# A change to a kernel

A Trainium2 kernel in Tile for eight cores. Each change is traced through the code before it is run; then its result is given, and at the end why.

## The inputs

From the reference program:

~~~python
D_MODEL = 1024
BATCH = 1
SEQ = 1024
DEPTH = 1
D_MIX = D_MODEL
D_A = D_MIX // 2
D_B = D_MIX - D_A
HEAD_DIM = 64
N_GROUPS_A = D_A // HEAD_DIM
N_GROUPS_B = D_B // HEAD_DIM
K_SHORT = 3
K_CONFORMER = 31
K_FFN = 3
D_FF = 2816
D_IN = 3 * D_A + 2 * D_B
RMS_EPS = 1e-6
LN_EPS = 1e-5
kernel_name = "hybrid_shortconv_conformer_convffn_block"
_drawn_inputs = setup_float32
def setup_float32(seed: int = 0) -> dict:
    key = jax.random.key(0)
    ks = jax.random.split(key, 16)
    f32 = jnp.float32
    def nrm(k, shape, scale):
        return jax.random.normal(k, shape, f32) * scale
    return {
        "x": jax.random.normal(ks[0], (BATCH, SEQ, D_MODEL), f32),
        "norm_mix_g": 1.0 + nrm(ks[1], (DEPTH, D_MODEL), 0.05),
        "w_in": nrm(ks[2], (DEPTH, D_MODEL, D_IN), D_MODEL ** -0.5),
        "conv_a_w": nrm(ks[3], (DEPTH, K_SHORT, D_A), K_SHORT ** -0.5),
        "conv_b_w": nrm(ks[4], (DEPTH, K_CONFORMER, D_B), K_CONFORMER ** -0.5),
        "conv_b_b": nrm(ks[5], (DEPTH, D_B), 0.02),
        "ln_b_g": 1.0 + nrm(ks[6], (DEPTH, D_B), 0.05),
        "ln_b_b": nrm(ks[7], (DEPTH, D_B), 0.02),
        "w_out": nrm(ks[8], (DEPTH, D_MIX, D_MODEL), D_MIX ** -0.5),
        "norm_ffn_g": 1.0 + nrm(ks[9], (DEPTH, D_MODEL), 0.05),
        "w_gate": nrm(ks[10], (DEPTH, D_MODEL, D_FF), D_MODEL ** -0.5),
        "w_up": nrm(ks[11], (DEPTH, D_MODEL, D_FF), D_MODEL ** -0.5),
        "conv_ffn_w": nrm(ks[12], (DEPTH, K_FFN, D_FF), K_FFN ** -0.5),
        "w_down": nrm(ks[13], (DEPTH, D_FF, D_MODEL), D_FF ** -0.5),
        "norm_final_g": 1.0 + nrm(ks[14], (D_MODEL,), 0.05),
    }
def setup_float32(seed=0):
    import zlib
    import numpy as np
    out = dict(_drawn_inputs(seed))
    spreads = {}
    factors = {'conv_b_b': 4.19, 'ln_b_b': 7.642}
    for name, (base, spread) in spreads.items():
        noise = np.random.default_rng([zlib.crc32(name.encode()), seed]).standard_normal(out[name].shape)
        drawn = base * np.exp(spread * noise) if base else spread * noise
        out[name] = __import__('jax').numpy.asarray(drawn.astype(out[name].dtype))
    for name, factor in factors.items():
        out[name] = (out[name] * factor).astype(out[name].dtype)
    return out
def setup_inputs():
    return {k: jnp.asarray(v).astype(jnp.bfloat16) for k, v in setup_float32(0).items()}
~~~

## The kernel

This version passes the check below. Lines that stand in the diff are not repeated here, as marked.

~~~python
import concourse.bass as bass
from concourse import mybir
from concourse.libnrt import (
    TRN2_NUM_CORES_PER_NODE as NODE,
    PhysicalAddress,
    get_dma_mask_from_physical,
    logical_to_physical_core_id,
)
from concourse.kernels.custom_comms.operand import DstId, remote_transfer
BF = mybir.dt.bfloat16
F32 = mybir.dt.float32
ACT = mybir.ActivationFunctionType
ALU = mybir.AluOpType
S, D, DFF = 1024, 1024, 2816
HALO = 16
NT = 288
XP = 96
# ... lines 18 to 23 stand in the diff
        "conv_b_w": (None, None, "hbm"),
        "conv_b_b": (None, "hbm"),
        "w_gate": (None, None, "hbm"),
        "w_up": (None, None, "hbm"),
        "conv_ffn_w": (None, None, "hbm"),
        "w_down": (None, "hbm", None),
    }
def _phys(arm, r):
    lg = arm.logical - arm.logical % 8 + r
    return logical_to_physical_core_id(lg, arm.node_id_4 & 1, trn_type="TRN2")
def _split_engines(src, dsts, per):
    taken, masks = 0, []
    for d in dsts:
        free = get_dma_mask_from_physical(src, d) & ~taken
        mine = [e for e in range(16) if free >> e & 1][:per]
        assert len(mine) == per
        m = sum(1 << e for e in mine)
        taken |= m
        masks.append(m)
    return masks
def kernel(tc, ins, outs):
# ... lines 45 to 50 stand in the diff
        tc.tile_pool(name="wts", bufs=1) as wts,
        tc.tile_pool(name="act", bufs=1) as act,
# ... lines 53 to 58 stand in the diff
        xt = [act.tile([XP, D], BF, name=f"xt{j}") for j in range(3)]
        xo = act.tile([65, 2, D], BF, name="xo")
        wi = {s: wts.tile([128, KD, 256], BF, name=f"wi{s}") for s in range(5)}
        wo = wts.tile([128, 8, D], BF, name="wo")
        FC = [(0, 4), (4, 8), (8, 11)]
# ... lines 64 to 88 stand in the diff
        V.memset(onb[:], 1.0)
        onl = cst.tile([128, 128], BF, name="onl")
# ... lines 91 to 245 stand in the diff
                A.activation(th[:], gt[:], ACT.Tanh, scale=0.5)
                pv_ = proj(SEG_V, i)
                vr = wrk2.tile([128, NT], BF, name="vr")
                V.scalar_tensor_tensor(vr[:], pv_[:], 0.5, R[:], ALU.mult, ALU.mult)
                u = act.tile([128, NT + 4], BF, name=f"u{i}")
# ... lines 251 to 266 stand in the diff
                        PE.matmul(pu[32 * s:32 * s + 32, :], idb[:, 32 * g:32 * g + 32], U[i][:, s:s + NW],
                                  start=True, stop=True, tile_position=(0, 32 * s), skip_group_check=True)
                    if g % 2 == 0:
# ... lines 270 to 335 stand in the diff
                return XM[dt // 3][:, dt % 3, :]
            for dt in range(8):
# ... lines 338 to 367 stand in the diff
                    (m,) = _split_engines(me, [pp], 16)
# ... lines 369 to 447 stand in the diff
~~~

## The check

Each version is built for the chip and then run in the instruction-level simulator with its race detector on. The run must end, and the outputs must be finite and agree with the reference within bounds. A version can fail by a data race, a semaphore race, a deadlock, NaN or inf, wrong values, a read of memory that it has not written, or a refusal by the build. The simulator fills memory that was never written with NaN and refuses most reads of bytes that still belong to an earlier tile. Tile gives a tile its slot at its first write; tiles of one tag take their slots in the order in which the code first writes them, while other ready work may be reordered; a deadlock over slots is found when the kernel is built. The race detector takes semaphore waits and drains, with what follows from them, as order. Queue order serves between TensorE's matmuls and transposes, except in the row-tile case below; on another engine it does not order a compute instruction's write after an earlier compute instruction's read, whatever the distance. It also counts as data races, when nothing orders them, two engines on one PSUM bank and 32-partition quadrant, reads included; two matmuls from different row tiles of one tiling mode into one bank and quadrant; and two Pool instructions in which different Q7 cores both read or both write the same 16 partitions, the cores being counted from each operand's start partition. A wait on an engine's compute instruction covers its earlier compute instructions. Most reads of SBUF or PSUM bytes last written under another tensor's name are refused, padding included.

## Change 1, to the kernel above

~~~diff
--- before.py
+++ after.py
@@ -18,6 +18,7 @@
 NB = 130
 NF = 11
 KD = D // 128
+DQ = D // 4
 def input_shard_spec():
     return {
         "conv_a_w": (None, None, "hbm"),
@@ -45,6 +46,7 @@
     nc = tc.nc
     out = outs[0]
     PE, V, A, G, SP = nc.tensor, nc.vector, nc.scalar, nc.gpsimd, nc.sync
+    ET = mybir.EngineType
     I = {k: v for k, v in ins.items()}
     with (
         tc.tile_pool(name="cst", bufs=1) as cst,
@@ -53,6 +55,7 @@
         tc.tile_pool(name="wrk", bufs=3) as wrk,
         tc.tile_pool(name="wrk2", bufs=2) as wrk2,
         tc.psum_pool(name="psb", bufs=8) as psb,
+        tc.manual_schedule(engines={ET.SP, ET.PE, ET.Pool}),
     ):
         def bank(shape, dt=F32):
             return psb.tile(shape, dt, name="bank", tag="bank")
@@ -64,25 +67,25 @@
         wg = [wts.tile([128, KD, (b - a) * 128], BF, name=f"wg{a}") for a, b in FC]
         wu = [wts.tile([128, KD, (b - a) * 128], BF, name=f"wu{a}") for a, b in FC]
         wd = [wts.tile([128, (b - a), D], BF, name=f"wd{a}") for a, b in FC]
-        NV = 65
-        vrow = cst.tile([NV, 128], BF, name="vrow")
+        NVA, NVB = 16, 49
+        vrA = cst.tile([NVA, 128], BF, name="vrA")
+        vrB = cst.tile([NVB, 128], BF, name="vrB")
         cw = cst.tile([32, 256], BF, name="cw")
-        gfin = cst.tile([128, D], BF, name="gfin")
+        gfin = cst.tile([128, DQ], BF, name="gfin")
         mask = cst.tile([128, NB], F32, name="mask")
         zero_d = nc.inline_tensor(__import__("numpy").zeros((128, 1), dtype="float32"), name="zcol")
         A.preload_act_table_set("silu_and_others")
+        wz = cst.tile([128, 512], BF, name="wz")
+        V.memset(wz[:], 0.0)
         V.memset(xt[0][0:HALO, :], 0.0)
         V.memset(xt[2][64:XP, :], 0.0)
-        V.memset(xo[0:1, 0, :], 0.0)
-        V.memset(xo[64:65, 1, :], 0.0)
-        V.memset(cw[:], 0.0)
-        V.memset(mask[:], 1.0)
         idf = cst.tile([128, 128], F32, name="idf")
         G.memset(idf[:], 1.0)
         G.affine_select(out=idf[:], in_=idf[:], pattern=[[-1, 128]], compare_op=ALU.is_equal,
                         fill=0.0, base=0, channel_multiplier=1)
         idb = cst.tile([128, 128], BF, name="idb")
         V.tensor_copy(idb[:], idf[:])
+        V.memset(cw[:], 0.0)
         onf = cst.tile([128, 128], F32, name="onf")
         V.memset(onf[:], 1.0)
         onb = cst.tile([128, 128], BF, name="onb")
@@ -91,155 +94,130 @@
         V.memset(onl[:], 1.0 / 512)
         nhalf = cst.tile([128, 4], F32, name="nhalf")
         V.memset(nhalf[:], -0.5)
+        epl = cst.tile([1, 65], F32, name="epl")
+        V.memset(epl[:], 512 * 1e-5)
+        V.memset(mask[:], 1.0)
         w_in = I["w_in"][0].rearrange("(k p) (s h c) -> s h p k c", p=128, s=5, h=2)
-        w_out = I["w_out"][0].rearrange("(ab h j p) d -> ab h p j d", ab=2, h=2, j=2, p=128)
+        w_out = I["w_out"][0].rearrange("(b j p) d -> b p j d", b=4, p=128)
         x = I["x"][0]
         SEG_H, SEG_BG, SEG_CG, SEG_V, SEG_G = range(5)
-        def rows(vec, n):
-            return vec.rearrange("(o n) -> o n", n=n)
-        off = {}
-        o = 0
-        def vload(name, src, n):
-            nonlocal o
-            A.dma_start(out=vrow[o:o + n, :], in_=src)
-            off[name] = o
-            o += n
-        vload("gm", rows(I["norm_mix_g"][0], 128), 8)
-        vload("gf", rows(I["norm_ffn_g"][0], 128), 8)
-        for t in range(3):
-            vload(f"ca{t}", rows(I["conv_a_w"][0][t], 128), 2)
-        vload("cbb", rows(I["conv_b_b"][0], 128), 2)
-        for t in range(3):
-            vload(f"cf{t}", rows(I["conv_ffn_w"][0][t], 128), NF)
+        for arm in tc.SwitchCoreId([ET.SP], n=NODE):
+            r = arm.logical % 8
+            base = 256 * (r // 2) - HALO
+            for j in (1, 0, 2):
+                lo, hi = base + XP * j, base + XP * (j + 1)
+                a, b = max(lo, 0), min(hi, S)
+                SP.dma_start(out=xt[j][a - lo:b - lo, :], in_=x[a:b, :])
+        def rows(vec):
+            return vec.rearrange("(o n) -> o n", n=128)
+        def rows2(mat):
+            return mat.rearrange("t (o n) -> (t o) n", n=128)
+        A.dma_start(out=vrA[0:8, :], in_=rows(I["norm_mix_g"][0]))
         A.dma_start(out=cw[0:31, :], in_=I["conv_b_w"][0])
-        off["lg"], off["lb"] = o, o + 4
-        with tc.manual_schedule(engines={mybir.EngineType.SP}):
-            for arm in tc.SwitchCoreId([mybir.EngineType.SP], n=NODE):
-                r = arm.logical % 8
-                q, h = r // 2, r % 2
-                base = 256 * q - HALO
-                for j in range(3):
-                    lo, hi = base + XP * j, base + XP * (j + 1)
-                    a, b = max(lo, 0), min(hi, S)
-                    SP.dma_start(out=xt[j][a - lo:b - lo, :], in_=x[a:b, :])
-                lg = I["ln_b_g"][0].rearrange("(h j p) -> h j p", h=2, p=128)
-                lb = I["ln_b_b"][0].rearrange("(h j p) -> h j p", h=2, p=128)
-                for hh in range(2):
-                    src = h if hh == 0 else 1 - h
-                    SP.dma_start(out=vrow[off["lg"] + 2 * hh:off["lg"] + 2 * hh + 2, :], in_=lg[src])
-                    SP.dma_start(out=vrow[off["lb"] + 2 * hh:off["lb"] + 2 * hh + 2, :], in_=lb[src])
-                for s in (SEG_G, SEG_V, SEG_CG, SEG_H, SEG_BG):
-                    SP.dma_start(out=wi[s][:], in_=w_in[s, h])
-                b0 = 256 * q + 128 * h - 1
-                for a in range(2):
-                    lo = b0 + 65 * a
-                    c, d = max(lo, 0), min(lo + 65, S)
-                    SP.dma_start(out=xo[c - lo:d - lo, a, :], in_=x[c:d, :])
-                if r == 0:
-                    SP.dma_start(out=mask[:, 0:1], in_=zero_d[:])
-                if r == 7:
-                    SP.dma_start(out=mask[:, NB - 1:NB], in_=zero_d[:])
-                for ab in range(2):
-                    for hh in range(2):
-                        src = h if hh == 0 else 1 - h
-                        SP.dma_start(out=wo[:, ab * 4 + hh * 2:ab * 4 + hh * 2 + 2, :], in_=w_out[ab, src])
-            wgs = I["w_gate"][0].rearrange("(k p) c -> p k c", p=128)
-            wus = I["w_up"][0].rearrange("(k p) c -> p k c", p=128)
-            wds = I["w_down"][0].rearrange("(f p) d -> p f d", p=128)
-            for c, (a, b) in enumerate(FC):
-                SP.dma_start(out=wg[c][:], in_=wgs[:, :, a * 128:b * 128])
-                SP.dma_start(out=wu[c][:], in_=wus[:, :, a * 128:b * 128])
-            for c, (a, b) in enumerate(FC):
-                SP.dma_start(out=wd[c][:], in_=wds[:, a:b, :])
-            SP.dma_start(out=gfin[:], in_=I["norm_final_g"][:].partition_broadcast(128))
+        A.dma_start(out=vrA[8:14, :], in_=rows2(I["conv_a_w"][0]))
+        A.dma_start(out=vrA[14:16, :], in_=rows(I["conv_b_b"][0]))
+        for arm in tc.SwitchCoreId([ET.SP], n=NODE):
+            r = arm.logical % 8
+            q, h = r // 2, r % 2
+            for s in (SEG_G, SEG_V, SEG_H, SEG_CG, SEG_BG):
+                SP.dma_start(out=wi[s][:], in_=w_in[s, h])
+            b0 = 256 * q + 128 * h - 1
+            for a in range(2):
+                lo = b0 + 65 * a
+                c, d = max(lo, 0), min(lo + 65, S)
+                SP.dma_start(out=xo[c - lo:d - lo, a, :], in_=x[c:d, :])
+            if r == 0:
+                SP.dma_start(out=mask[:, 0:1], in_=zero_d[:])
+            if r == 7:
+                SP.dma_start(out=mask[:, NB - 1:NB], in_=zero_d[:])
+        offB = {"gf": 0, "lg": 8, "lb": 12, "cf0": 16, "cf1": 16 + NF, "cf2": 16 + 2 * NF}
+        SP.dma_start(out=vrB[8:12, :], in_=rows(I["ln_b_g"][0]))
+        SP.dma_start(out=vrB[12:16, :], in_=rows(I["ln_b_b"][0]))
+        SP.dma_start(out=vrB[0:8, :], in_=rows(I["norm_ffn_g"][0]))
+        SP.dma_start(out=vrB[16:49, :], in_=rows2(I["conv_ffn_w"][0]))
+        for b in (2, 3, 0, 1):
+            SP.dma_start(out=wo[:, 2 * b:2 * b + 2, :], in_=w_out[b])
+        wgs = I["w_gate"][0].rearrange("(k p) c -> p k c", p=128)
+        wus = I["w_up"][0].rearrange("(k p) c -> p k c", p=128)
+        wds = I["w_down"][0].rearrange("(f p) d -> p f d", p=128)
+        for c, (a, b) in enumerate(FC):
+            SP.dma_start(out=wg[c][:], in_=wgs[:, :, a * 128:b * 128])
+            SP.dma_start(out=wu[c][:], in_=wus[:, :, a * 128:b * 128])
+        for c, (a, b) in enumerate(FC):
+            SP.dma_start(out=wd[c][:], in_=wds[:, a:b, :])
+        for s in range(4):
+            SP.dma_start(out=gfin[32 * s:32 * s + 32, :],
+                         in_=I["norm_final_g"][DQ * s:DQ * s + DQ].partition_broadcast(32))
         CV = act.tile([128, 4, NB], BF, name="CV")
         YA = act.tile([128, 4, NB], BF, name="YA")
         HP = act.tile([128, KD, NB], BF, name="HP")
-        DR = act.tile([128, D], BF, name="DR")
-        res = act.tile([128, 2, 8, 512], BF, name="res")
-        G.memset(res[:].rearrange("p a b c -> p (a b c)").bitcast(F32), 0.0)
+        DR = act.tile([128, 2, 512], BF, name="DR")
+        res = act.tile([128, 4, 8, DQ], BF, name="res")
         with tc.collective(replica_groups=[list(range(8))],
-                           shared_outs=[CV[:], YA[:], HP[:], DR[:], res[:]], sems=6) as cc:
-            s_cv, s_ya, s_h, s_d, s_f0, s_f1 = cc.sems
-            pv = bank([128, 128], BF)
-            PE.transpose(pv[:, :NV], vrow[:], idb[:NV, :NV])
-            vec = cst.tile([128, NV], F32, name="vec")
-            V.tensor_copy(vec[:], pv[:, :NV])
-            def col(name, i):
-                return vec[:, off[name] + i:off[name] + i + 1]
+                           shared_outs=[CV[:], YA[:], HP[:], DR[:], res[:]], sems=9) as cc:
+            s_cv, s_ya, s_h, s_d0, s_d1, *s_f = cc.sems
+            pz = bank([128, 512])
+            for _ in range(7):
+                PE.matmul(pz[:], wz[:, 0:128], wz[:], start=True, stop=True, skip_group_check=True)
+            pv = bank([128, NVA], BF)
+            PE.transpose(pv[:], vrA[:], idb[:NVA, :NVA])
+            vA = cst.tile([128, NVA], F32, name="vA")
+            V.tensor_copy(vA[:], pv[:])
             xT = act.tile([128, KD, NT], BF, name="xT")
             ssq = act.tile([XP, 3], F32, name="ssq")
-            for j in range(3):
+            junk = act.tile([128, D], BF, name="junk")
+            pw = None
+            for n, j in enumerate((1, 0, 2)):
                 pt = bank([128, KD, XP], BF)
                 for k in range(KD):
                     PE.transpose(pt[:, k, :], xt[j][:, k * 128:(k + 1) * 128], idb[:XP, :XP])
                 V.tensor_tensor(xT[:, :, XP * j:XP * (j + 1)], pt[:],
-                                vec[:, off["gm"]:off["gm"] + 8].unsqueeze(2).to_broadcast([128, KD, XP]),
-                                ALU.mult)
-                junk = act.tile([128, D], BF, name="junk", tag="junk")
+                                vA[:, 0:8].unsqueeze(2).to_broadcast([128, KD, XP]), ALU.mult)
                 A.activation(junk[:XP, :], xt[j][:], ACT.Square, accum_out=ssq[:, j:j + 1])
+                if n == 0:
+                    pw = bank([128, 8, 8])
+                    for g in range(8):
+                        for s in range(4):
+                            PE.matmul(pw[32 * s:32 * s + 32, g, :], cw[:, 32 * g:32 * g + 32],
+                                      idb[0:32, s:s + 29:4], start=True, stop=True,
+                                      tile_position=(0, 32 * s), skip_group_check=True)
             ms = act.tile([XP, 3], F32, name="ms")
             V.tensor_scalar(ms[:], ssq[:], 1.0 / D, 1e-6, ALU.mult, ALU.add)
             rs = act.tile([XP, 3], F32, name="rs")
             G.tensor_tensor(rs[:], ms[:], nhalf[:XP, :3], ALU.pow)
-            pr = bank([128, NT])
-            for j in range(3):
-                dg = wrk2.tile([XP, XP], F32, name="dg")
-                V.tensor_scalar_mul(dg[:], idf[:XP, :XP], rs[:, j:j + 1])
-                PE.matmul(pr[:, XP * j:XP * (j + 1)], onf[:XP, :], dg[:], start=True, stop=True)
-            R = act.tile([128, NT], F32, name="R")
-            V.tensor_copy(R[:], pr[:])
-            R2 = act.tile([128, NT], F32, name="R2")
-            G.tensor_tensor(R2[:], R[:], R[:], ALU.mult)
-            pw = bank([128, 8, 8])
-            for g in range(8):
-                for s in range(4):
-                    PE.matmul(pw[32 * s:32 * s + 32, g, :], cw[:, 32 * g:32 * g + 32],
-                              idb[0:32, s:s + 29:4], start=True, stop=True, tile_position=(0, 32 * s),
-                              skip_group_check=True)
             m32 = cst.tile([128, 32], F32, name="m32")
             V.tensor_reduce(m32[:], idf[:].rearrange("p (j c) -> p c j", c=32), mybir.AxisListType.X, ALU.add)
             wst = cst.tile([128, 64], F32, name="wst")
-            V.tensor_copy(wst[:], pw[:].rearrange("p g k -> p (g k)"))
+            A.copy(wst[:], pw[:].rearrange("p g k -> p (g k)"))
             W4 = cst.tile([128, 64, 32], BF, name="W4")
-            G.tensor_tensor(W4[:], wst[:].unsqueeze(2).to_broadcast([128, 64, 32]),
-                            m32[:].unsqueeze(1).to_broadcast([128, 64, 32]), ALU.mult)
-            def token_rstd(nm, parts, scale, eps):
-                n = len(parts)
-                pc = bank([65, n, 2])
-                for m, (src, ch) in enumerate(parts):
-                    for a in range(2):
-                        for j in range(ch):
-                            PE.matmul(pc[:, m, a:a + 1], src[:, j, 65 * a:65 * a + 65], onb[:, 0:1],
-                                      start=(j == 0), stop=(j == ch - 1), skip_group_check=True)
-                ve = act.tile([65, 2], F32, name=f"ve_{nm}")
-                if n == 1:
-                    V.tensor_scalar(ve[:], pc[:, 0, :], scale, eps, ALU.mult, ALU.add)
-                else:
-                    mc = act.tile([65, 2], F32, name=f"mc_{nm}")
-                    V.tensor_scalar_mul(mc[:], pc[:, 0, :], scale)
-                    m2 = act.tile([65, 2], F32, name=f"m2_{nm}")
-                    V.tensor_tensor(m2[:], mc[:], mc[:], ALU.mult)
-                    vv = act.tile([65, 2], F32, name=f"vv_{nm}")
-                    V.scalar_tensor_tensor(vv[:], pc[:, 1, :], scale, m2[:], ALU.mult, ALU.subtract)
-                    V.tensor_scalar(ve[:], vv[:], 0.0, eps, ALU.max, ALU.add)
-                rc = act.tile([65, 2], F32, name=f"rc_{nm}")
-                G.tensor_tensor(rc[:], ve[:], nhalf[:65, 0:2], ALU.pow)
-                pb = bank([128, NB])
-                for a in range(2):
-                    dg = act.tile([65, 65], F32, name=f"dg_{nm}{a}")
-                    V.tensor_scalar_mul(dg[:], idf[:65, :65], rc[:, a:a + 1])
-                    PE.matmul(pb[:, 65 * a:65 * a + 65], onf[:65, :], dg[:], start=True, stop=True)
-                return pb
-            def proj(seg, i, lo=0, hi=NT):
+            for i in range(2):
+                G.tensor_tensor(W4[:, 32 * i:32 * i + 32, :],
+                                wst[:, 32 * i:32 * i + 32].unsqueeze(2).to_broadcast([128, 32, 32]),
+                                m32[:].unsqueeze(1).to_broadcast([128, 32, 32]), ALU.mult)
+            def proj(seg, i, lo=0, hi=NT, mid=None):
                 p = bank([128, NT])
                 for k in range(KD):
                     PE.matmul(p[:, lo:hi], wi[seg][:, k, 128 * i:128 * (i + 1)], xT[:, k, lo:hi],
                               start=(k == 0), stop=(k == KD - 1))
+                    if mid and k == 3:
+                        mid()
                 return p
+            NW = 286
+            u4 = act.tile([128, 8, NW], BF, name="u4")
+            Yt = act.tile([128, 4, 258], BF, name="Yt")
+            R = act.tile([128, NT], F32, name="R")
+            R2 = act.tile([128, NT], F32, name="R2")
             U = []
-            for i in range(2):
+            def gated(i):
                 pg = proj(SEG_G, i)
+                if i == 0:
+                    pr = bank([128, NT])
+                    for j in range(3):
+                        dg = wrk2.tile([XP, XP], F32, name="dg")
+                        V.tensor_scalar_mul(dg[:], idf[:XP, :XP], rs[:, j:j + 1])
+                        PE.matmul(pr[:, XP * j:XP * (j + 1)], onf[:XP, :], dg[:], start=True, stop=True)
+                    V.tensor_copy(R[:], pr[:])
+                    G.tensor_tensor(R2[:], R[:], R[:], ALU.mult)
                 gt = wrk2.tile([128, NT], BF, name="gt")
                 V.tensor_tensor(gt[:], pg[:], R[:], ALU.mult)
                 th = wrk2.tile([128, NT], BF, name="th")
@@ -251,16 +229,7 @@
                 G.memset(u[:, NT:], 0.0)
                 V.scalar_tensor_tensor(u[:, :NT], th[:], 1.0, vr[:], ALU.add, ALU.mult)
                 U.append(u)
-            Yt = act.tile([128, 4, 258], BF, name="Yt")
-            CA = []
-            for i in range(2):
-                pc = proj(SEG_CG, i, 14, 274)
-                ca = wrk2.tile([128, 260], F32, name="ca")
-                V.tensor_tensor(ca[:], pc[:, 14:274], R2[:, 14:274], ALU.mult)
-                CA.append(ca)
-            NW = 286
-            u4 = act.tile([128, 8, NW], BF, name="u4")
-            for i in range(2):
+            def replicate(i):
                 for g in range(4):
                     pu = bank([128, NW])
                     for s in range(4):
@@ -270,66 +239,111 @@
                         A.copy(u4[:, 4 * i + g, :], pu[:])
                     else:
                         V.tensor_copy(u4[:, 4 * i + g, :], pu[:])
-            CC = []
-            for i in range(2):
-                ph = proj(SEG_H, i, 14, 274)
-                ch = wrk2.tile([128, 260], BF, name="ch")
-                V.tensor_tensor(ch[:], ph[:, 14:274], CA[i][:], ALU.mult)
-                CC.append(ch)
-            for i in range(2):
+            def conv_b(i):
                 pc = bank([128, 258])
                 for k in range(8):
                     for g in range(4):
                         PE.matmul(pc[32 * g:32 * g + 32, :], W4[:, (4 * i + g) * 8 + k, :],
                                   u4[:, 4 * i + g, 4 * k:4 * k + 258], start=(k == 0), stop=(k == 7),
                                   tile_position=(0, 32 * g), skip_group_check=True)
-                A.activation(Yt[:, 2 + i, :], pc[:], ACT.Identity, bias=col("cbb", i))
+                A.activation(Yt[:, 2 + i, :], pc[:], ACT.Identity, bias=vA[:, 14 + i:15 + i])
             def pair_send(idx, dst, sem):
-                for arm in tc.SwitchCoreId([mybir.EngineType.Pool], n=NODE):
+                for arm in tc.SwitchCoreId([ET.Pool], n=NODE):
                     r = arm.logical % 8
                     h = r % 2
                     me, pa = _phys(arm, r), _phys(arm, r ^ 1)
                     masks = _split_engines(me, [me, me, pa, pa], 4)
                     tr = []
                     for t, (m, d) in enumerate(zip(masks, (me, me, pa, pa))):
-                        own = t < 2
                         a = PhysicalAddress.from_phys(d)
-                        blk = h if own else 1 - h
+                        blk = h if t < 2 else 1 - h
                         j = t % 2
                         tr.append(remote_transfer(
                             dst_ids=[DstId(rid=a.rid, pnc=a.pnc)], dma_engine_mask=m, remote_sem=sem.sem,
                             src=Yt[:, idx + j, 128 * blk:128 * blk + NB],
-                            dst=dst[:, (0 if own else 2) + j, :]))
+                            dst=dst[:, 2 * h + j, :]))
                     cc.remote_dma_fused(tr)
                 cc.wait_inc(sem, 16, acquire=[dst[:]])
+            C4 = [None, None]
+            HH = [None, None]
+            def a_h(i):
+                ph = proj(SEG_H, i, 14, 274)
+                hh = wrk2.tile([128, 260], F32, name="hh")
+                V.tensor_tensor(hh[:], ph[:, 14:274], R2[:, 14:274], ALU.mult)
+                HH[i] = hh
+            def a_cg(i, mid=None):
+                pc = proj(SEG_CG, i, 14, 274, mid)
+                ch = wrk2.tile([128, 260], BF, name="ch")
+                V.tensor_tensor(ch[:], pc[:, 14:274], HH[i][:], ALU.mult)
+                c1 = wrk2.tile([128, 258], F32, name="c1", tag="cx")
+                A.activation(c1[:], ch[:, 0:258], ACT.Copy, scale=vA[:, 8 + i:9 + i])
+                c2 = wrk2.tile([128, 258], F32, name="c2", tag="cy")
+                V.scalar_tensor_tensor(c2[:], ch[:, 1:259], vA[:, 10 + i:11 + i], c1[:], ALU.mult, ALU.add)
+                c3 = wrk2.tile([128, 258], F32, name="c3", tag="cx")
+                V.scalar_tensor_tensor(c3[:], ch[:, 2:260], vA[:, 12 + i:13 + i], c2[:], ALU.mult, ALU.add)
+                c4 = wrk2.tile([128, 258], F32, name="c4")
+                G.tensor_tensor(c4[:], c3[:], R[:, 15:273], ALU.mult)
+                C4[i] = c4
+            def a_bg(i):
+                pb = proj(SEG_BG, i, 15, 273)
+                V.tensor_tensor(Yt[:, i, :], pb[:, 15:273], C4[i][:], ALU.mult)
+            def col_sums(pc, m, src, ch, extra=None):
+                for a in range(2):
+                    for j in range(ch):
+                        PE.matmul(pc[:, m, a:a + 1], src[:, j, 65 * a:65 * a + 65], onb[:, 0:1],
+                                  start=(j == 0), stop=(j == ch - 1 and not extra), skip_group_check=True)
+                    if extra:
+                        PE.matmul(pc[:, m, a:a + 1], extra[:], onf[0:1, 0:1], start=False, stop=True,
+                                  skip_group_check=True)
+            def to_all(rc, nm):
+                pb = bank([128, NB])
+                for a in range(2):
+                    dg = act.tile([65, 65], F32, name=f"dg_{nm}{a}")
+                    V.tensor_scalar_mul(dg[:], idf[:65, :65], rc[:, a:a + 1])
+                    PE.matmul(pb[:, 65 * a:65 * a + 65], onf[:65, :], dg[:], start=True, stop=True)
+                return pb
+            gated(0)
+            gated(1)
+            replicate(0)
+            a_h(0)
+            replicate(1)
+            conv_b(0)
+            conv_b(1)
             pair_send(2, CV, s_cv)
-            for i in range(2):
-                c1 = wrk2.tile([128, 258], F32, name="c1", tag="cx")
-                V.tensor_scalar_mul(c1[:], CC[i][:, 0:258], col("ca0", i))
-                c2 = wrk2.tile([128, 258], F32, name="c2", tag="cy")
-                V.scalar_tensor_tensor(c2[:], CC[i][:, 1:259], col("ca1", i), c1[:], ALU.mult, ALU.add)
-                c3 = wrk2.tile([128, 258], F32, name="c3", tag="cx")
-                V.scalar_tensor_tensor(c3[:], CC[i][:, 2:260], col("ca2", i), c2[:], ALU.mult, ALU.add)
-                c4 = wrk2.tile([128, 258], F32, name="c4", tag="cy")
-                G.tensor_tensor(c4[:], c3[:], R[:, 15:273], ALU.mult)
-                pb = proj(SEG_BG, i, 15, 273)
-                V.tensor_tensor(Yt[:, i, :], pb[:, 15:273], c4[:], ALU.mult)
-            pair_send(0, YA, s_ya)
+            a_cg(0)
+            a_h(1)
             sq = act.tile([128, 4, NB], BF, name="sq")
             A.activation(sq[:], CV[:], ACT.Square)
+            pcl = bank([65, 2, 2])
             pst = bank([128, NB])
-            for j in range(4):
-                PE.matmul(pst[:], onl[:], CV[:, j, :], start=(j == 0), stop=(j == 3))
-            lr = token_rstd("ln", [(CV, 4), (sq, 4)], 1.0 / 512, 1e-5)
-            mu = act.tile([128, NB], F32, name="mu")
-            V.tensor_copy(mu[:], pst[:])
+            rcl = act.tile([65, 2], F32, name="rcl")
             cen = act.tile([128, 4, NB], BF, name="cen")
-            V.tensor_tensor(cen[:], CV[:], mu[:].unsqueeze(1).to_broadcast([128, 4, NB]), ALU.subtract)
-            nrm = act.tile([128, 4, NB], BF, name="nrm")
-            V.tensor_tensor(nrm[:], cen[:], lr[:].unsqueeze(1).to_broadcast([128, 4, NB]), ALU.mult)
-            YB = act.tile([128, 4, NB], BF, name="YB")
-            for j in range(4):
-                A.activation(YB[:, j, :], nrm[:, j, :], ACT.Silu, bias=col("lb", j), scale=col("lg", j))
+            def ln_stats():
+                col_sums(pcl, 0, CV, 4)
+                col_sums(pcl, 1, sq, 4, epl)
+                for j in range(4):
+                    PE.matmul(pst[:], onl[:], CV[:, j, :], start=(j == 0), stop=(j == 3), skip_group_check=True)
+                m2 = act.tile([65, 2], F32, name="m2")
+                A.activation(m2[:], pcl[:, 0, :], ACT.Square, scale=1.0 / 512)
+                ve = act.tile([65, 2], F32, name="ve")
+                V.scalar_tensor_tensor(ve[:], pcl[:, 1, :], 1.0 / 512, m2[:], ALU.mult, ALU.subtract)
+                vx = act.tile([65, 2], F32, name="vx")
+                V.tensor_scalar_max(vx[:], ve[:], 1e-5)
+                G.tensor_tensor(rcl[:], vx[:], nhalf[:65, 0:2], ALU.pow)
+                mu = act.tile([128, NB], F32, name="mu")
+                A.copy(mu[:], pst[:])
+                V.tensor_tensor(cen[:], CV[:], mu[:].unsqueeze(1).to_broadcast([128, 4, NB]), ALU.subtract)
+            a_cg(1, ln_stats)
+            a_bg(0)
+            a_bg(1)
+            pair_send(0, YA, s_ya)
+            pvb = bank([128, NVB], BF)
+            PE.transpose(pvb[:], vrB[:], idb[:NVB, :NVB])
+            vB = cst.tile([128, NVB], F32, name="vB")
+            V.tensor_copy(vB[:], pvb[:])
+            def colB(name, i):
+                return vB[:, offB[name] + i:offB[name] + i + 1]
+            lr = to_all(rcl, "ln")
             DT = [(0, 3), (3, 6), (6, 8)]
             XM = [bank([128, b - a, NB]) for a, b in DT]
             def xm(dt):
@@ -338,30 +352,80 @@
                 for a in range(2):
                     PE.matmul(xm(dt)[:, 65 * a:65 * a + 65], xo[:, a, dt * 128:(dt + 1) * 128], idb[:65, :65],
                               start=(dt % 3 == 0 and a == 0), stop=False, skip_group_check=True)
-            for c in range(8):
+            nrm = act.tile([128, 4, NB], BF, name="nrm")
+            YB = act.tile([128, 4, NB], BF, name="YB")
+            for j in range(0, 4, 2):
+                V.tensor_tensor(nrm[:, j:j + 2, :], cen[:, j:j + 2, :],
+                                lr[:].unsqueeze(1).to_broadcast([128, 2, NB]), ALU.mult)
+            for j in range(4):
+                A.activation(YB[:, j, :], nrm[:, j, :], ACT.Silu, bias=colB("lb", j), scale=colB("lg", j))
                 for dt in range(8):
-                    y = YA[:, c, :] if c < 4 else YB[:, c - 4, :]
-                    PE.matmul(xm(dt), wo[:, c, dt * 128:(dt + 1) * 128], y, start=False, stop=(c == 7),
+                    PE.matmul(xm(dt), wo[:, 4 + j, dt * 128:(dt + 1) * 128], YB[:, j, :], start=False, stop=False,
                               skip_group_check=True)
             hT = act.tile([128, KD, NB], BF, name="hT")
             hs = act.tile([128, KD, NB], BF, name="hs")
             xr = act.tile([128, KD, NB], BF, name="xr")
             for b, (a, e) in enumerate(DT):
+                for j in range(4):
+                    for dt in range(a, e):
+                        PE.matmul(xm(dt), wo[:, j, dt * 128:(dt + 1) * 128], YA[:, j, :], start=False,
+                                  stop=(j == 3), skip_group_check=True)
                 V.tensor_tensor(hT[:, a:e, :], XM[b][:],
-                                vec[:, off["gf"] + a:off["gf"] + e].unsqueeze(2).to_broadcast([128, e - a, NB]),
-                                ALU.mult)
+                                vB[:, a:e].unsqueeze(2).to_broadcast([128, e - a, NB]), ALU.mult)
                 A.activation(hs[:, a:e, :], XM[b][:], ACT.Square)
             for b, (a, e) in enumerate(DT):
                 A.copy(xr[:, a:e, :], XM[b][:])
-            rf = token_rstd("ffn", [(hs, KD)], 1.0 / D, 1e-6)
+            ST = [act.tile([128, NF, 128], BF, name=f"st{b}") for b in range(2)]
             RF = act.tile([128, NB], F32, name="RF")
+            def chunk(f):
+                c = 0 if f < 4 else 1 if f < 8 else 2
+                return c, (f - FC[c][0]) * 128
+            def unit_mm(blk, f):
+                H = hT if blk == 0 else HP
+                c, fo = chunk(f)
+                p = bank([128, NB + 128])
+                for k in range(KD):
+                    PE.matmul(p[:, :NB], wg[c][:, k, fo:fo + 128], H[:, k, :], start=(k == 0), stop=(k == KD - 1),
+                              skip_group_check=True)
+                for k in range(KD):
+                    PE.matmul(p[:, NB:], wu[c][:, k, fo:fo + 128], H[:, k, 1:129], start=(k == 0),
+                              stop=(k == KD - 1), skip_group_check=True)
+                return p
+            def unit_el(blk, f, p):
+                if blk == 0:
+                    gs = wrk.tile([128, NB], BF, name="gs")
+                    V.tensor_tensor(gs[:], p[:, :NB], RF[:], ALU.mult)
+                else:
+                    gs = p
+                t1 = wrk.tile([128, 128], F32, name="t1")
+                A.activation(t1[:], gs[:, 1:129], ACT.Copy, scale=colB("cf1", f))
+                t2 = wrk.tile([128, 128], F32, name="t2")
+                V.scalar_tensor_tensor(t2[:], gs[:, 0:128], colB("cf0", f), t1[:], ALU.mult, ALU.add)
+                t3 = wrk.tile([128, 128], F32, name="t3")
+                V.scalar_tensor_tensor(t3[:], gs[:, 2:130], colB("cf2", f), t2[:], ALU.mult, ALU.add)
+                si = wrk.tile([128, 128], BF, name="si")
+                A.activation(si[:], t3[:], ACT.Silu)
+                if blk == 0:
+                    sr = wrk.tile([128, 128], BF, name="sr")
+                    G.tensor_tensor(sr[:], si[:], RF[:, 1:129], ALU.mult)
+                    si = sr
+                V.tensor_tensor(ST[blk][:, f, :], p[:, NB:], si[:], ALU.mult)
+            pend = [unit_mm(0, 0), unit_mm(0, 1)]
+            pcf = bank([65, 1, 2])
+            col_sums(pcf, 0, hs, KD)
+            vf = act.tile([65, 2], F32, name="vf")
+            V.tensor_scalar(vf[:], pcf[:, 0, :], 1.0 / D, 1e-6, ALU.mult, ALU.add)
+            rcf = act.tile([65, 2], F32, name="rcf")
+            G.tensor_tensor(rcf[:], vf[:], nhalf[:65, 0:2], ALU.pow)
+            pend += [unit_mm(0, 2), unit_mm(0, 3)]
+            rf = to_all(rcf, "ffn")
             V.tensor_tensor(RF[:], rf[:], mask[:], ALU.mult)
             hN = act.tile([128, KD, NB], BF, name="hN")
             for k in range(0, KD, 4):
                 G.tensor_tensor(hN[:, k:k + 4, :], hT[:, k:k + 4, :],
                                 RF[:].unsqueeze(1).to_broadcast([128, 4, NB]), ALU.mult)
             def partner_send(dst, src, sem):
-                for arm in tc.SwitchCoreId([mybir.EngineType.Pool], n=NODE):
+                for arm in tc.SwitchCoreId([ET.Pool], n=NODE):
                     r = arm.logical % 8
                     me, pp = _phys(arm, r), _phys(arm, r ^ 1)
                     a = PhysicalAddress.from_phys(pp)
@@ -369,79 +433,81 @@
                     cc.remote_dma(dst, src, remote_sem=sem, pid=a.pnc, routing_id=a.rid, dma_engine_mask=m)
                 cc.wait_inc(sem, 16, acquire=[dst])
             partner_send(HP[:], hN[:], s_h)
-            ST = [act.tile([128, NF, 128], BF, name=f"st{b}") for b in range(2)]
-            for blk in range(2):
-                H = hT if blk == 0 else HP
+            for f in range(NF):
+                unit_el(0, f, pend[f])
+                if f + 4 < NF:
+                    pend.append(unit_mm(0, f + 4))
+            for f in range(NF):
+                unit_el(1, f, unit_mm(1, f))
+            dp = act.tile([128, 2, 512], BF, name="dp")
+            for half, sem in ((0, s_d0), (1, s_d1)):
+                p = bank([128, 512])
                 for f in range(NF):
-                    c = 0 if f < 4 else 1 if f < 8 else 2
-                    fo = (f - FC[c][0]) * 128
-                    pg = bank([128, NB])
-                    for k in range(KD):
-                        PE.matmul(pg[:], wg[c][:, k, fo:fo + 128], H[:, k, :], start=(k == 0), stop=(k == KD - 1))
-                    pu = bank([128, 128])
-                    for k in range(KD):
-                        PE.matmul(pu[:], wu[c][:, k, fo:fo + 128], H[:, k, 1:129], start=(k == 0), stop=(k == KD - 1))
-                    if blk == 0:
-                        gs = wrk.tile([128, NB], BF, name="gs")
-                        V.tensor_tensor(gs[:], pg[:], RF[:], ALU.mult)
-                    else:
-                        gs = pg
-                    t1 = wrk.tile([128, 128], F32, name="t1")
-                    A.activation(t1[:], gs[:, 1:129], ACT.Copy, scale=col("cf1", f))
-                    t2 = wrk.tile([128, 128], F32, name="t2")
-                    V.scalar_tensor_tensor(t2[:], gs[:, 0:128], col("cf0", f), t1[:], ALU.mult, ALU.add)
-                    t3 = wrk.tile([128, 128], F32, name="t3")
-                    V.scalar_tensor_tensor(t3[:], gs[:, 2:130], col("cf2", f), t2[:], ALU.mult, ALU.add)
-                    si = wrk.tile([128, 128], BF, name="si")
-                    A.activation(si[:], t3[:], ACT.Silu)
-                    if blk == 0:
-                        sr = wrk.tile([128, 128], BF, name="sr")
-                        G.tensor_tensor(sr[:], si[:], RF[:, 1:129], ALU.mult)
-                        si = sr
-                    V.tensor_tensor(ST[blk][:, f, :], pu[:], si[:], ALU.mult)
-            def down(ps, st, half, start, stop):
-                for f in range(NF):
-                    c = 0 if f < 4 else 1 if f < 8 else 2
-                    PE.matmul(ps[:], st[:, f, :], wd[c][:, f - FC[c][0], 512 * half:512 * half + 512],
-                              start=(start and f == 0), stop=(stop and f == NF - 1), skip_group_check=True)
-            dp = act.tile([128, D], BF, name="dp")
-            for half in range(2):
-                p = bank([128, 512])
-                down(p, ST[1], half, True, True)
-                A.copy(dp[:, 512 * half:512 * half + 512], p[:])
-            partner_send(DR[:], dp[:], s_d)
-            E = []
-            fs = act.tile([128, 2], F32, name="fs")
-            for half in range(2):
-                p = bank([128, 512])
-                for j in range(4):
-                    PE.matmul(p[:, 128 * j:128 * j + 128], xr[:, 4 * half + j, 1:129], idb[:],
-                              start=(j == 0), stop=False, skip_group_check=True)
-                down(p, ST[0], half, False, False)
-                PE.matmul(p[:], idb[:], DR[:, 512 * half:512 * half + 512], start=False, stop=True,
-                          skip_group_check=True)
-                jk = act.tile([128, D], BF, name="jk", tag="junk")
-                A.activation(jk[:, :512], p[:], ACT.Square, accum_out=fs[:, half:half + 1])
-                E.append(p)
-            fm = act.tile([128, 1], F32, name="fm")
-            V.tensor_tensor(fm[:], fs[:, 0:1], fs[:, 1:2], ALU.add)
-            fe = act.tile([128, 1], F32, name="fe")
-            V.tensor_scalar(fe[:], fm[:], 1.0 / D, 1e-6, ALU.mult, ALU.add)
-            fr = act.tile([128, 1], F32, name="fr")
-            G.tensor_tensor(fr[:], fe[:], nhalf[:, 0:1], ALU.pow)
-            fin = act.tile([128, 2, 512], BF, name="fin")
-            for half, sem in ((0, s_f0), (1, s_f1)):
-                V.scalar_tensor_tensor(fin[:, half, :], E[half][:], fr[:], gfin[:, 512 * half:512 * half + 512],
-                                       ALU.mult, ALU.mult)
-                for arm in tc.SwitchCoreId([mybir.EngineType.Pool], n=NODE):
+                    c, fo = chunk(f)
+                    PE.matmul(p[:], ST[1][:, f, :], wd[c][:, fo // 128, 512 * half:512 * half + 512],
+                              start=(f == 0), stop=(f == NF - 1), skip_group_check=True)
+                A.copy(dp[:, half, 0:256], p[:, 0:256])
+                V.tensor_copy(dp[:, half, 256:512], p[:, 256:512])
+                partner_send(DR[:, half, :], dp[:, half, :], sem)
+            Qm = cst.tile([128, 4, 32], F32, name="Qm")
+            V.tensor_copy(Qm[:], m32[:].unsqueeze(1).to_broadcast([128, 4, 32]))
+            fin = act.tile([128, 4, DQ], BF, name="fin")
+            fs = act.tile([128, 4], F32, name="fs")
+            E = [bank([128, DQ]) for _ in range(4)]
+            drf = DR[:].rearrange("p a b -> p (a b)")
+            def own(p, fa, fb):
+                t0 = 32 * p
+                if fa == 0:
+                    for j in range(2):
+                        for s in range(4):
+                            PE.matmul(E[p][32 * s:32 * s + 32, 128 * j:128 * j + 128],
+                                      xr[:, 2 * s + j, 1 + t0:33 + t0], idb[:], start=(j == 0), stop=False,
+                                      tile_position=(0, 32 * s), skip_group_check=True)
+                for f in range(fa, fb):
+                    c, fo = chunk(f)
+                    for s in range(4):
+                        PE.matmul(E[p][32 * s:32 * s + 32, :], ST[0][:, f, t0:t0 + 32],
+                                  wd[c][:, fo // 128, DQ * s:DQ * s + DQ], start=False, stop=False,
+                                  tile_position=(0, 32 * s), skip_group_check=True)
+            def received(p):
+                for s in range(4):
+                    PE.matmul(E[p][32 * s:32 * s + 32, :], idb[:, 32 * p:32 * p + 32], drf[:, DQ * s:DQ * s + DQ],
+                              start=False, stop=True, tile_position=(0, 32 * s), skip_group_check=True)
+                jk = wrk2.tile([128, DQ], BF, name="jk")
+                A.activation(jk[:], E[p][:], ACT.Square, accum_out=fs[:, p:p + 1])
+            def finish(p):
+                pq = bank([128, 1])
+                PE.matmul(pq[:], Qm[:].rearrange("p a b -> p (a b)"), fs[:, p:p + 1], start=True, stop=True)
+                fe = wrk2.tile([128, 1], F32, name="fe")
+                V.tensor_scalar(fe[:], pq[:], 1.0 / D, 1e-6, ALU.mult, ALU.add)
+                fr = wrk2.tile([128, 1], F32, name="fr")
+                G.tensor_tensor(fr[:], fe[:], nhalf[:, 0:1], ALU.pow)
+                V.scalar_tensor_tensor(fin[:, p, :], E[p][:], fr[:], gfin[:], ALU.mult, ALU.mult)
+                for arm in tc.SwitchCoreId([ET.Pool], n=NODE):
                     r = arm.logical % 8
                     me, zz = _phys(arm, r), _phys(arm, 0)
                     a = PhysicalAddress.from_phys(zz)
                     m = get_dma_mask_from_physical(me, zz)
-                    cc.remote_dma(res[:, half, r, :], fin[:, half, :], remote_sem=sem, pid=a.pnc,
+                    cc.remote_dma(res[:, p, r, :], fin[:, p, :], remote_sem=s_f[p], pid=a.pnc,
                                   routing_id=a.rid, dma_engine_mask=m)
                     if r == 0:
                         n = sum(bin(get_dma_mask_from_physical(_phys(arm, i), zz)).count("1") for i in range(8))
-                        cc.wait_inc(sem, n, acquire=[res[:, half]])
-                ov = out[0].rearrange("(r p) (v d) -> p v r d", p=128, v=2)
-                (SP if half == 0 else A).dma_start(out=ov[:, half], in_=res[:, half])
+                        cc.wait_inc(s_f[p], n, acquire=[res[:, p]])
+                ov = out[0].rearrange("(r v t) (s c) -> v s t r c", v=4, t=32, c=DQ)
+                for arm in tc.SwitchCoreId([ET.SP], n=NODE):
+                    if arm.logical % 8 == 0:
+                        for s in range(4):
+                            SP.dma_start(out=ov[p, s], in_=res[32 * s:32 * s + 32, p])
+            own(0, 0, NF)
+            own(1, 0, 4)
+            received(0)
+            own(1, 4, NF)
+            received(1)
+            finish(0)
+            own(2, 0, NF)
+            received(2)
+            finish(1)
+            own(3, 0, NF)
+            received(3)
+            finish(2)
+            finish(3)
~~~

### Trace

1. The diff, hunk by hunk.
 - `DQ = 256` and `ET` are added, and `tc.manual_schedule` over SP, PE and Pool now covers the whole body.
 - Constants: `vrow` splits into `vrA` (16 rows) and `vrB` (49), and `gfin` becomes `[128, 256]`. `wz` and `epl` are new. Four memsets (two on `xo`, plus `cw` and `mask`) leave the early block.
 - Loads: `xt` is first, in order 1, 0, 2. `wo` and the LN vectors are in natural channel order.
 - `DR` and `res` are reshaped, the `res` memset is dropped, and there are 9 semaphores.
 - Front end: warm-up matmuls into `pz`, `pw` moved up, `W4` built in two halves, and `gated`, `replicate`, `a_h`, `a_cg`, `a_bg` as functions.
 - Middle: `pair_send` writes block `2 * h + j`. LN statistics run inside a projection, and the YB half of `w_out` comes before YA.
 - FFN: one bank for gate and up, four units ahead, and the down result sent in halves.
 - Tail: `E` is four banks with column tiles, `Qm` sums over quadrants, and there are four sends. Only core 0 stores.

2. Do the moved memsets all return? `V.memset(cw[:], 0.0)` returns after `idb`, and `V.memset(mask[:], 1.0)` after `epl`. Both precede their DMAs in the code, so Tile orders those writes. For `xt`, `V.memset(xt[0][0:HALO, :], 0.0)` and `V.memset(xt[2][64:XP, :], 0.0)` stay. With q = 0 the base is -16, and the DMA fills rows 16..95 of `xt[0]`. With q = 3, j = 2, lo is 944, and the DMA fills rows 0..79 with 80..95 zeroed. `xt` is complete.

3. Who writes every row of `xo`, a `[65, 2, D]` tile? The lines `V.memset(xo[0:1, 0, :], 0.0)` and `V.memset(xo[64:65, 1, :], 0.0)` are removed, and no added line names `xo` in a memset. The only writer left is `SP.dma_start(out=xo[c - lo:d - lo, a, :], in_=x[c:d, :])`.
 - r = 0: b0 = -1. For a = 0, lo = -1, c = 0, d = 64, so rows 1..64 are written and row 0 is not. For a = 1, lo = 64 and all 65 rows are written.
 - r = 3: q = 1, h = 1, b0 = 383, and both halves are full.
 - r = 7: b0 = 895. For a = 1, lo = 960, d = 1024, so rows 0..63 are written and row 64 is not.

4. Is the missing row read? `PE.matmul(xm(dt)[:, 65 * a:65 * a + 65], xo[:, a, dt * 128:(dt + 1) * 128], idb[:65, :65], ...)` takes all 65 partitions as the contraction. On core 0, a = 0, row 0 enters every product. Every output column sums `xo[0, m] * idb[0, n]`, and the fill value times zero is still NaN. So all 65 columns of that half become bad for dt = 0..7, not only the halo column. `mask` acts later and multiplies, so it cannot remove a NaN. `xo` has its own name in a `bufs=1` pool, so no earlier writer under that name supplied zeros. This is a read of never-written bytes on cores 0 and 7, on every schedule.

5. Could something fail earlier? First, the PSUM slots, eight under tag `bank`. The tile calls for `pcl` and `pst` come before `a_cg(1)`, but their first writes come at k = 3 inside its `proj`, so the order is p, `pcl`, `pst`. Their readers (`m2`, `ve`, `mu`) need no later PE work. At the FFN, three XM banks, four pending units and `pcf` make eight. `rf` gets a slot because `vf` frees `pcf` and the `xr` copies free XM. The tail holds four E banks with `pq`. No cycle appears.

6. Pool order. `pair_send(2, ...)` waits for 16 increments: four transfers on four engines each, two local and two from the partner. The partner issues its own before waiting. After it come `c4` of half 0, the `rcl` power, then `c4` of half 1, in the order in which their inputs arise. `partner_send(HP[:], hN[:], s_h)` precedes the `sr` products, and the partner's `hN` needs none of those. Each final semaphore belongs to one send, `s_f[p]`, and only core 0 waits.

7. Accumulation bits. The Trainium skill's PSUM page says that a first matmul clears the bits of its bank over the quadrants it writes. In `own`, j = 0 clears quadrant s, and j = 1 finds clear bits and overwrites columns 128..255. In `unit_mm` the up group starts only after the gate group has ended. In `ln_stats` the interrupted projection is in a different bank. In `col_sums` each group closes before the next one starts. All column tiles use row position 0, so no two row tiles meet.

8. Channel and vector indices. Sender h writes blocks 2h and 2h+1 on both cores, and `wo[:, 2 * b:2 * b + 2, :]` and the `lg`, `lb` rows follow the same natural order. `vA` columns 8+i, 10+i, 12+i are the three taps over two groups, and 14+i is the bias. H times CG commutes, with `R2` applied once. `epl` adds 512e-5, which becomes 1e-5 after the 1/512 factor.

9. Tail and operands. `res[32 * s:32 * s + 32, p]` is 32 x 8 x 256, as is `ov[p, s]`. Dropping the `res` memset is covered: core 0 reads only after `cc.wait_inc(s_f[p], n, acquire=[res[:, p]])`, and every core sends all 128 partitions. What the check reads from other cores' outputs is not printed. No added VectorE instruction takes two PSUM tensors, since `ve`, `nrm`, `ch` and `c2` pair one with SBUF. No Pool operand is in PSUM.

10. Weighing. The one certain fault is row 0 of `xo` half 0 on core 0, with row 64 of half 1 on core 7. Both are consumed whole by the residual matmuls into XM. No build cycle, race or earlier bad read was found before that point. The fault should be met at that matmul as a read of unwritten SBUF. Its consequence is NaN through the block to the output, so a report worded as NaN is the near alternative.

Verdict before the run: it reads memory that it has not written, or goes out of bounds (chance of passing: 3 in 100).

### Result

The version read memory that it had not written, or went out of bounds.

~~~text
concourse.bass_interp.WorkerFailure: Worker process crashed during simulation: 1 (exit code 1)
Worker 1 raised RuntimeError: Attempt to read data for sbuf tensor xo_117 (id: 9) accessed memory that's partially uninitialized
~~~

## Trying a fix

Step 3 found it: `xo` (the message's `xo_117`) lost its two edge memsets, so row 0 of half 0 on r = 0 and row 64 of half 1 on r = 7 stay unwritten. The message's 1 is a worker number, not shown to be r. The repair restores both zero rows before the loads.

~~~diff
--- before.py
+++ after.py
@@ -80,4 +80,6 @@
         V.memset(xt[0][0:HALO, :], 0.0)
         V.memset(xt[2][64:XP, :], 0.0)
+        V.memset(xo[0:1, 0, :], 0.0)
+        V.memset(xo[64:65, 1, :], 0.0)
         idf = cst.tile([128, 128], F32, name="idf")
         G.memset(idf[:], 1.0)
~~~

Every row of both halves of `xo` now has a writer on each core, and Tile orders the memsets before the overlapping loads. No tile, bank or semaphore is added. The risk is a fault behind the first one: the new column-tiled tail, the four final sends, or outputs that only core 0 stores. Their indices, accumulation starts and waits agree on a recount, so passing is likely. Chance of passing: 84 in 100.

The patched version passed the check.

The run confirms that the two missing rows were all that this check found wrong; the patched version was not run on a chip. The patch cures the fault, since both rows now hold real zeros before the residual matmuls read them. It gives up only the removal of these two memsets and keeps the rest of the change.

## Why change 1 failed

The deciding rule is the check's own: memory must be written before it is read, and a matmul reads every partition of its operand, whether or not the result is used later. Before the change, the two edge memsets stood ahead of the clipped loads and supplied the rows that those loads leave out at the two ends of the sequence.

On a chip (not run) the row would hold stale bytes. Finite ones reach only the halo column, which `mask` zeroes and `xr[..., 1:129]` skips. A stale NaN or inf would spoil all 65 columns of that half.

The trace in hindsight. Step 3 decided it, and its row counts recount correctly. Step 4 correctly followed those rows into the full 65-partition contraction, ahead of `mask`.

Two reasons given in the trace are wrong. Step 6 treats `cc.wait_inc` as a wait in Pool's order; by default it declares a coming count and itself holds no engine, and this core's later accesses of the `acquire` buffers wait for it. Step 9 lists `c2` among the instructions that pair a PSUM tensor with SBUF, but `ch` and `c1` are both SBUF tiles.

The message settles that the bad read is reported at a read of `xo`, before any NaN in an output. The pass of the patched version, which changes only these rows, shows that the slot order, sends, accumulation and tail raise no further fault under this check. What the check reads from the other cores' outputs stays open, as step 9 says.

To carry over. When a rewrite drops memsets ahead of a clipped halo load, compute the rows that the load fills on the first and last core, and compare them with the partitions that the matmul contracts. A mask applied after the contraction does not stand in for the missing zeros.
